# A change to a kernel

A Trainium2 kernel in raw Bass. Each change is traced through the code before it is run; then its result is given, and at the end why.

## The inputs

From the reference program:

~~~python
D_MODEL = 1024
BATCH = 1
SEQ = 512
DEPTH = 1
HEAD_DIM = 64
N_Q_HEADS = D_MODEL // HEAD_DIM
N_KV_HEADS = N_Q_HEADS // 4
D_CONV = D_MODEL
CONV_WIDTH = 3
WINDOW = 128
BLOCK = 128
D_FF = ((8 * D_MODEL // 3 + 127) // 128) * 128
EPS = 1e-6
SPLITS = [D_CONV, D_CONV, D_CONV,
          N_Q_HEADS * HEAD_DIM, N_KV_HEADS * HEAD_DIM, N_KV_HEADS * HEAD_DIM,
          D_MODEL, D_MODEL]
D_IN = sum(SPLITS)
kernel_name = "hybrid_gated_conv_swa_encoder_block"
_drawn_inputs = setup_inputs
def setup_inputs(seed: int = 0) -> dict:
    key = jax.random.key(seed)
    ks = jax.random.split(key, 16)
    nrm = jax.random.normal
    f32 = jnp.float32
    L, D = DEPTH, D_MODEL
    return {
        "x": nrm(ks[0], (BATCH, SEQ, D), f32),
        "c": nrm(ks[1], (BATCH, D), f32),
        "w_ada": nrm(ks[2], (L, D, 6 * D), f32) * (0.5 * D ** -0.5),
        "b_ada": nrm(ks[3], (L, 6 * D), f32) * 0.01,
        "norm1_gain": 1.0 + 0.02 * nrm(ks[4], (L, D), f32),
        "w_in": nrm(ks[5], (L, D, D_IN), f32) * D ** -0.5,
        "conv_w": nrm(ks[6], (L, CONV_WIDTH, D_CONV), f32) * CONV_WIDTH ** -0.5,
        "q_gain": 1.0 + 0.02 * nrm(ks[7], (L, HEAD_DIM), f32),
        "k_gain": 1.0 + 0.02 * nrm(ks[8], (L, HEAD_DIM), f32),
        "sink": 0.5 * nrm(ks[9], (L, N_Q_HEADS), f32),
        "w_o": nrm(ks[10], (L, D, D), f32) * D ** -0.5,
        "norm2_gain": 1.0 + 0.02 * nrm(ks[11], (L, D), f32),
        "w_up": nrm(ks[12], (L, D, 2 * D_FF), f32) * D ** -0.5,
        "ffn_conv_w": nrm(ks[13], (L, CONV_WIDTH, D_FF), f32) * CONV_WIDTH ** -0.5,
        "ffn_conv_b": 0.01 * nrm(ks[14], (L, D_FF), f32),
        "w_down": nrm(ks[15], (L, D_FF, D), f32) * D_FF ** -0.5,
    }
def setup_inputs(seed=0):
    import zlib
    import numpy as np
    out = dict(_drawn_inputs(seed))
    spreads = {}
    factors = {'b_ada': 4.606,
     'norm1_gain': 7.692,
     'q_gain': 200.0,
     'k_gain': 200.0,
     'sink': 8.0,
     'norm2_gain': 64.0,
     'ffn_conv_b': 200.0}
    for name, (base, spread) in spreads.items():
        noise = np.random.default_rng([zlib.crc32(name.encode()), seed]).standard_normal(out[name].shape)
        drawn = base * np.exp(spread * noise) if base else spread * noise
        out[name] = __import__('jax').numpy.asarray(drawn.astype(out[name].dtype))
    for name, factor in factors.items():
        out[name] = (out[name] * factor).astype(out[name].dtype)
    return out
~~~

## The kernel

This version passes the check below. Parts that the changes do not touch are left out, as marked.

~~~python
import concourse.bass as bass
from concourse import mybir
from contextlib import ExitStack
import numpy as np
class Tally:
    def __init__(self, eng, sem):
        self.eng, self.sem, self.n, self.turn = eng, sem, 0, 0
    def enter(self, i, per):
        self.start, self.per, self.turn = self.n, per, i * per
    def leave(self, turns):
        assert self.n - self.start == self.per, (self.n - self.start, self.per)
        self.n, self.turn = self.start + turns * self.per, 0
# ... lines 13 to 15 left out
    def link(self, ins):
        self.inc(ins)
        self.eng.wait_ge(self.sem, self.turn + self.n)
def encoder_block(nc, x, c, w_ada, b_ada, norm1_gain, w_in, conv_w, q_gain, k_gain, sink, w_o,
# ... lines 20 to 22 left out
    MUL, ADD, SUB, MAX = ALU.mult, ALU.add, ALU.subtract, ALU.max
    P = 128
    S, D = x.shape[1], x.shape[2]
    KT = D // P
    NB = S // P
    HD = q_gain.shape[1]
    H = D // HD
    KV = H // 4
    HG = H // KV
    FF = w_down.shape[1]
    FT = FF // P
    PC = 2 * P
    EPS = 1e-6
    BAND = 3 * P
    MASKED = -1e35
    GELU_C, GELU_S = 0.044715, float(np.sqrt(2 / np.pi))
    RS = 1.0 / np.sqrt(HD)
    COL_B, COL_C, COL_U, COL_Q = 0, D, 2 * D, 3 * D
    COL_K = 4 * D
    COL_V = COL_K + KV * HD
    COL_GA = COL_V + KV * HD
    COL_GB = COL_GA + D
    NM = 6
    P_MIX = 0
# ... lines 47 to 54 stand in the diff
    PA_FW, PA_FB = ROWS1, ROWS1 + 3 * FT
    ROWS2 = 4 * FT
    HT = KT // 2
    RING = 8
    def k_rows(w):
        return w[0].rearrange("(k p) n -> p k n", p=P)
    wi, wo, wu, wd = k_rows(w_in), k_rows(w_o), k_rows(w_up), k_rows(w_down)
    out_v = out[0].rearrange("(b p) n -> p b n", p=P)
    ctx = ExitStack()
    with ctx:
        def sb(name, shape, dt=fp32, into=ctx):
            return into.enter_context(nc.sbuf_tensor(name, shape, dt))
        def sem(name):
            return ctx.enter_context(nc.semaphore(name))
        sb("low_end", [P, 480])
        start = ExitStack()
        x_nat = sb("x_nat", [P, NB, D], into=start)
        ada0 = sb("ada0", [P, RING, 2, 2, PC], into=start)
        acc0 = sb("acc0", [P, 2 * PC], into=start)
        kv_hi = sb("kv_hi", [P, KT, 2 * PC], f32r, into=start)
        kv_lo = sb("kv_lo", [P, KT, 2 * PC], f32r, into=start)
        start.close()
        mixer = ExitStack()
        merged = sb("merged", [P, KT, S], into=mixer)
        k_st = sb("k_st", [P, 2, KV, S], f32r, into=mixer)
        q_st = sb("q_st", [P, HG, S], f32r, into=mixer)
# ... lines 81 to 85 left out
        ada = sb("ada", [P, 2, D], into=mixer)
        acc = sb("acc", [P, D], into=mixer)
        mixer.close()
        third = ExitStack()
        sb("third_below", [P, KT * S + 2 * KV * S], into=third)
# ... lines 91 to 95 left out
        g_hi = sb("g_hi", [P, FT, S], f32r, into=channel)
        g_lo = sb("g_lo", [P, FT, S], f32r, into=channel)
        channel.close()
        sb("union", [P, 2 * FT * S])
        h_hi = sb("h_hi", [P, KT, S], f32r)
        h_lo = sb("h_lo", [P, KT, S], f32r)
        xT = sb("xT", [P, KT, S])
        w_raw = sb("w_raw", [P, 2, 8, PC])
        w_hi = sb("w_hi", [P, 2, 2, 8, P], f32r)
        w_lo = sb("w_lo", [P, 2, 2, 8, P], f32r)
        par = sb("par", [P, ROWS1 + ROWS2])
        mod = sb("mod", [P, 6 * KT])
        amp = sb("amp", [P, 2, KT])
        c_act = sb("c_act", [P, 2, KT])
        ident = sb("ident", [P, P])
        ones = sb("ones", [P, P])
# ... lines 112 to 115 left out
        a_buf = sb("a_buf", [P, 2, S])
        b_buf = sb("b_buf", [P, 2, S])
        y_buf = sb("y_buf", [P, 2, S])
        pad_f = sb("pad_f", [P, 2 * (S + 2)])
        pad = [pad_f[:, u * (S + 2):(u + 1) * (S + 2)] for u in range(2)]
        hT = x_nat[:, :, :].rearrange("p b d -> p (b d)").rearrange("p (k n) -> p k n", n=S)
        kv_raw = [b_buf[:, 0, :], b_buf[:, 1, :], y_buf[:, 0, :], y_buf[:, 1, :]]
        spare = prob[:, :, :, :].rearrange("p i h j -> p (i h j)")
        k_sq = spare[:, 0:NB * PC]
        k_n = spare[:, NB * PC:3 * NB * PC].rearrange("p (b j o d) -> p b j o d", b=NB, j=KV, o=2)
        par_rows = w_raw[:, 1, :, :].rearrange("p k n -> p (k n)")
        bank = [ctx.enter_context(nc.psum_tensor(f"bank{i}", [P, S], fp32)) for i in range(8)]
        SC, TB, OB, MB = (2, 3), (4, 5), 6, 7
        par_in, sink_in = sem("par_in"), sem("sink_in")
        c_in = sem("c_in")
        x_in = [sem(f"x_in{b}") for b in range(NB)]
        ada0_in = [sem(f"ada0_in{k}") for k in range(RING)]
# ... lines 133 to 139 stand in the diff
        hi_ready = sem("hi_ready")
        lo_ready = sem("lo_ready")
        units_done = sem("units_done")
        par_t, par_c = sem("par_transposed"), sem("par_copied")
        c_t, c_th = sem("c_transposed"), sem("c_tanh")
        x_sq = sem("x_squared")
        x_rstd, xd_done, xr_done = sem("x_rstd"), sem("x_diag"), sem("x_rstd_spread")
        r_copy, xr_pool = sem("x_rstd_copied"), sem("x_normed_by_pool")
        ada_begun0 = sem("first_product")
        kvq_in = [sem(f"kvq_loaded{k}") for k in range(4)]
        kv_h, kv_l, q0_h, q0_l = sem("kv_high"), sem("kv_low"), sem("q_weights_high"), sem("q_weights_low")
# ... lines 151 to 175 left out
        t2_done, h2_h, h2_f = sem("h2_scaled"), sem("h2_high"), sem("h2_float")
        h2_ready, h2_ready_pool = sem("h2_ready"), sem("h2_ready_by_pool")
        a_free, b_free = sem("act_drained_ffn"), sem("dve_drained_ffn")
        conv_done, f_sq, z_done, f_th = sem("ffn_conv"), sem("ffn_squared"), sem("gelu_arg"), sem("gelu_tanh")
        ffn_tiles = sem("ffn_tiles")
        yt_done = sem("y_transposed")
        act_done, dve_done, pool_done = sem("act_steps"), sem("dve_steps"), sem("pool_steps")
        HS = S // 2
        WO_BANK = [2, 3, 0, 1, 4, 5]
        WO_HALVES = [(0, 6, 6), (0, 7, 7), (1, 6, 4), (1, 7, 5)]
# ... lines 186 to 189 left out
        def slot_of(n):
            return n % 2 if n < P_UP else 2 if n == P_UP else (n + 1) % 2
        def raw(n):
            return third_raw[:, :, :] if slot_of(n) == 2 else w_raw[:, slot_of(n), :, :]
# ... lines 194 to 211 left out
        def tb(f):
            return (a_buf, b_buf)[f % 4 // 2][:, f % 2, :]
        def at(i, per, n):
            return n if i is None else i * per + n
        TS = [[0, 1], [2, 3, 4], [5, 6, 7], [8, 9]]
# ... lines 217 to 228 left out
        ADA_TURN = (0, 2)
        GEMV_AT = {n + 1: n for n in range(KT)}
        def pv_slot(g, b):
            return TURN[g][b] + len(TS[b]) - 1
        def q_use(q, u):
            return (0, 2, 6, 10)[q] + u
        def ada_use(c, a):
            return (4, 8, 12, 14)[c] + a
        def act_drains(g, kind, u):
            return 6 * g + 2 * "CAG".index(kind) + u + 1
# ... lines 239 to 244 stand in the diff
            def load(i, per, n, src):
                if n == P_UP:
                    sp.wait_ge(s_done, KV * NB * HG)
                    sp.dma_start(raw(n), src).then_inc(third_in, 16)
# ... lines 249 to 255 stand in the diff
                    sp.dma_start(par_rows[rows:rows + n, 0:P],
                                 src.rearrange("a (f p) -> (a f) p", p=P)).then_inc(par_in, 16)
                    rows += n
                for r, src in enumerate((q_gain, k_gain)):
                    for a in range(2):
                        sp.dma_start(par_rows[rows + r:rows + r + 1, a * HD:(a + 1) * HD], src).then_inc(par_in, 16)
                sp.dma_start(par_rows[0:3 * FT, P:2 * P],
                             ffn_conv_w[0].rearrange("a (f p) -> (a f) p", p=P)).then_inc(par_in, 16)
                sp.dma_start(par_rows[3 * FT:4 * FT, P:2 * P],
                             ffn_conv_b.rearrange("a (f p) -> (a f) p", p=P)).then_inc(par_in, 16)
                sp.dma_start(sink_b[:, :], sink.to_broadcast([P, H])).then_inc(sink_in, 16)
            sp.dma_start(par_rows[0:KT, 0:P], c.rearrange("a (f p) -> (a f) p", p=P)).then_inc(c_in, 16)
            for b in range(NB):
                sp.dma_start(x_nat[:, b, :], x[0, b * P:(b + 1) * P, :]).then_inc(x_in[b], 16)
            def kvq(t):
                if t >= 4:
                    sp.wait_ge(kv_l, t - 3)
                rows = slice(t * P, (t + 1) * P)
                sp.dma_start(kv_raw[t % 4], w_in[0, rows, COL_K:COL_K + 2 * PC]).then_inc(kvq_in[t % 4], 16)
                sp.dma_start(w_raw[:, 0, t, :], w_in[0, rows, COL_Q:COL_Q + PC]).then_inc(kvq_in[t % 4], 16)
            def ada_tiles(i):
                by_tile = w_ada[0, :, 0:2 * D].rearrange("(k p) (s n) -> p k s n", p=P, s=2)
                for a in range(KT // 2):
                    n = i * (KT // 2) + a
                    if n >= RING:
                        sp.wait_ge(gemv_done, (KT - 1) * (i - 2) + 2 * a + 1)
                    for s in range(2):
                        sp.dma_start(ada0[:, n % RING, :, s, :],
                                     by_tile[:, 2 * a:2 * a + 2, s, i * PC:(i + 1) * PC]).then_inc(ada0_in[n % RING], 16)
# ... lines 285 to 292 left out
            sp.wait_ge(par_t, 2)
            COL = {"C": COL_C, "U": COL_U, "B": COL_B, "A": COL_GA, "Q": COL_Q, "G": COL_GB}
            def ada_load(c, k):
                if k == 0 and c:
                    sp.wait_ge(ada_done, c * (KT - 1) - 1)
                elif k == 1 and c:
                    sp.wait_ge(ada_done, c * (KT - 1))
                elif k == 2:
                    sp.wait_ge(ada_begun, c + 1)
                elif k > 2:
                    sp.wait_ge(ada_done, c * (KT - 1) + k - 2)
                else:
                    sp.wait_ge(kv_done, NB)
                sp.dma_start(ada[:, k % 2, :],
                             w_ada[0, k * P:(k + 1) * P, (c + 2) * D:(c + 3) * D]).then_inc(ada_in[k % 2], 16)
            for g in range(KV):
                for i, kind in enumerate(kinds(g)):
                    col = COL[kind] + (g + (kind == "Q")) * PC
                    load(None, 0, pair_of(g, i), wi[:, :, col:col + PC])
# ... lines 312 to 317 left out
            for n in range(D // PC):
                load(None, 0, P_WO + n, wo[:, :, n * PC:(n + 1) * PC])
                if n < 2:
                    ada_load(KV - 1, 4 + 2 * n)
                    ada_load(KV - 1, 5 + 2 * n)
            for n in range(2):
                load(None, 0, P_UP + n, wu[:, :, n * FF:n * FF + PC])
            with sp.Fori(2, FF // PC + 1) as j1:
                j = j1 - 1
                for n in range(2):
                    load(j - 1, 2, P_UP + n + 2, wu[:, :, bass.ds(j1 * PC + (n * FF - PC), PC)])
# ... lines 329 to 336 stand in the diff
            def low(i, per, n, units=(0, 1)):
                for u in units:
                    pool.wait_ge(hi_ready, at(i, 2 * per, 2 * n + u + 1))
                    pool.tensor_tensor(lo_of(n, u), raw(n)[:, :, u * P:(u + 1) * P],
                                       hi_of(n, u), SUB).then_inc(lo_ready, 1)
            def low_by_halves(n, u):
                pool.wait_ge(hi_ready, 2 * n + u + 1)
                for k in (slice(0, HT), slice(HT, KT)):
                    ins = pool.tensor_tensor(lo_of(n, u)[:, k, :], raw(n)[:, k, u * P:(u + 1) * P],
                                             hi_of(n, u)[:, k, :], SUB)
                ins.then_inc(lo_ready, 1)
            steps.link(pool.memset(ident[:, :], 0.0))
            pool.affine_select(out=ident[:, :], in_=ident[:, :], compare_op=ALU.not_equal, fill=1.0, base=0,
                               pattern=[[-1, P]], channel_multiplier=1).then_inc(const_done, 1)
            pool.memset(ones[:, :], 1.0).then_inc(const_done, 1)
# ... lines 352 to 354 left out
            steps.link(pool.affine_select(out=ndist[:, :], in_=ndist[:, :], compare_op=ALU.is_ge, fill=MASKED,
                                          base=2 * P, pattern=[[-1, BAND]], channel_multiplier=1))
            steps.link(pool.affine_select(out=ndist[:, :], in_=ndist[:, :], compare_op=ALU.is_ge, fill=MASKED,
                                          base=0, pattern=[[1, BAND]], channel_multiplier=-1))
            def start_low(t):
# ... lines 360 to 362 left out
                ins = pool.tensor_tensor(w_lo[:, 0, :, t, :], w_raw[:, 0, t, :].rearrange("p (u n) -> p u n", u=2),
                                         w_hi[:, 0, :, t, :], SUB)
                ins.then_inc(*((q0_l, 1) if t < KT - 1 else (lo_ready, 2)))
            pool.wait_ge(r_copy, 1)
            pool.wait_ge(xt_done, KT)
            for t in range(KT):
                pool.wait_ge(xt_out, t + 1)
                pool.tensor_tensor(hT[:, t, :], xT[:, t, :], a_buf[:, 0, :], MUL).then_inc(xr_pool, 1)
# ... lines 371 to 412 left out
        def _(act):
            steps = Tally(act, act_done)
            def high(i, per, n, units=(0, 1)):
# ... lines 416 to 418 left out
                else:
                    act.wait_ge(w_in_slot[slot_of(n)], at(i, 16 * per // 2, in_slot(n)))
                    before = n - 3 if n == P_UP + 1 else n - 2
                    if n >= 2:
                        act.wait_ge(units_done, at(i, 2 * per, 2 * before + 1 + units[-1]))
                for u in units:
                    act.activation(hi_of(n, u), raw(n)[:, :, u * P:(u + 1) * P],
                                   ACT.Copy).then_inc(hi_ready, 1)
# ... lines 427 to 437 left out
            def root(i, per, n, cols, src, dst):
                act.wait_ge(var_ready, at(i, per, n + 1))
                act.activation(st[:, dst, 0:cols], st[:, src, 0:cols], ACT.Sqrt).then_inc(root_ready, 1)
            def x_out(m):
                act.wait_ge(xt_done, m + 1)
                act.activation(xT[:, m, :], bank[m % 4][:, :], ACT.Copy).then_inc(xt_out, 1)
            def start_high(t):
                act.wait_ge(kvq_in[t % 4], 32 * (t // 4) + 32)
                act.activation(kv_hi[:, t, :], kv_raw[t % 4], ACT.Copy).then_inc(kv_h, 1)
# ... lines 447 to 473 left out
            act.activation(a_buf[:, 0, :], bank[4][:, :], ACT.Copy).then_inc(r_copy, 1)
            start_high(0)
            act.wait_ge(par_t, 2)
            for t, (r0, n) in enumerate(((0, ROWS1), (ROWS1, ROWS2))):
                act.activation(par[:, r0:r0 + n], bank[5][:, (t + 1) * P:(t + 1) * P + n], ACT.Copy).then_inc(par_c, 1)
# ... lines 479 to 489 left out
            def unit(n, u):
                act.wait_ge(units_done, 2 * n + u + 1)
            def query(q, u):
# ... lines 493 to 495 left out
                for o in range(2):
                    r = slice(o * HD, (o + 1) * HD)
                    act.activation(q_st[r, 2 * u + o, :], bank[u][r, :], ACT.Copy).then_inc(q_hi, 1)
# ... lines 499 to 503 left out
            for b in range(NB):
                act.wait_ge(kv_done, b + 1)
                act.activation(k_sq[:, b * PC:(b + 1) * PC], kv_bank(b)[:, 0:PC], ACT.Square).then_inc(kv_sq, 1)
# ... lines 507 to 510 left out
            for b in range(NB):
                act.wait_ge(kn_ready, b + 1)
                act.activation(v_st[:, b, :, 0, :], v_heads(b), ACT.Copy).then_inc(v_high, 1)
# ... lines 514 to 518 left out
            for g in range(KV):
                def conv_c(u):
                    unit(pair_of(g, 0), u)
                    act.wait_ge(mix_free, g * 2 + 1 + u)
                    act.activation(a_buf[:, u, :], bank[u][:, :], ACT.Copy).then_inc(g_act, 1)
# ... lines 524 to 536 left out
                def turned_high(ts):
                    for t in ts:
                        act.wait_ge(t_done, g * NT + (t + 1))
                        act.activation(pt_hi[:, t % 2, :], bank[TB[t % 2]][:, :], ACT.Copy).then_inc(pt_h, 1)
                def heads_low(b):
# ... lines 542 to 544 left out
                    for o in range(2):
                        act.activation(y_buf[o * HD:(o + 1) * HD, :, b * P:(b + 1) * P],
                                       bank[OB][HD:P, :].rearrange("p (u o q) -> p u o q", u=2, o=2)[:, :, o, :],
                                       ACT.Copy).then_inc(out_low, 1)
                def gate(kind, u):
# ... lines 550 to 554 left out
                    act.activation(b_buf[:, u, :], bank[u][:, :], ACT.Tanh, scale=0.5).then_inc(g_act, 1)
# ... lines 556 to 585 left out
            act.wait_ge(units_done, 2 * P_WO)
            for k in range(HT, KT):
                act.wait_ge(mix_free, k + 3)
                act.activation(h_hi[:, k, :], merged[:, k, :], ACT.Copy).then_inc(m_hi, 1)
            table_of_roots()
            for n in range(D // PC):
                high(None, 0, P_WO + n + (2 if n == D // PC - 1 else 1))
                if n == D // PC - 2:
                    high(None, 0, P_UP)
                for f in (2 * n, 2 * n + 1):
                    if f >= KT - 2:
                        continue
                    if f in (4, 5):
                        act.wait_ge(b_free, f - 3)
# ... lines 600 to 603 left out
                    act.activation(b_buf[:, f % 2, :], xT[:, f, :],
                                   ACT.Square).then_inc(a_free if f in (2, 3) else x2_sq, 1)
            def square_half(i):
# ... lines 607 to 609 left out
                act.activation(b_buf[:, f % 2, half(c)], xT[:, f, half(c)], ACT.Square).then_inc(sq_half, 1)
            def h2_high(m):
                c, f = m // KT, m % KT
                act.wait_ge(t2_done, m + 1)
                act.activation(h_hi[:, f, half(c)], tb(f)[:, half(c)], ACT.Identity,
                               bias=mod[:, 3 * KT + f:3 * KT + f + 1]).then_inc(h2_h, 1)
                if by_pool(m):
                    act.activation(tb(f)[:, half(c)], tb(f)[:, half(c)], ACT.Identity,
                                   bias=mod[:, 3 * KT + f:3 * KT + f + 1]).then_inc(h2_f, 1)
            square_half(0)
            square_half(1)
            root(None, 0, 2 + KV, 2, 1, 2)
            square_half(2)
            for m in range(2 * KT):
                h2_high(m)
                if m == 1:
# ... lines 626 to 631 stand in the diff
                    act.wait_ge(units_done, j * 4 + (U + u + 1))
                    act.activation(pad[u][:, 1:S + 1], bank[2 + u][:, :], ACT.Copy).then_inc(a_free, 1)
                high(j, 2, P_UP + 2)
                for u in range(2):
                    act.wait_ge(conv_done, j * 2 + (u + 1))
                    act.activation(b_buf[:, u, :], a_buf[:, u, :], ACT.Square).then_inc(f_sq, 1)
                for u in range(2):
                    act.wait_ge(z_done, j * 2 + (u + 1))
# ... lines 640 to 671 stand in the diff
                pe.matmul(dst, w_h, rhs_hi, start=first, stop=False)
                pe.matmul(dst, w_h, rhs_lo, start=False, stop=False)
                return pe.matmul(dst, w_l, rhs_hi, start=False, stop=last)
            pe.wait_ge(const_done, 1)
            pe.wait_ge(c_in, 16)
            pe.transpose(bank[5][:, 0:KT], par_rows[0:KT, 0:P], ident[0:KT, 0:KT]).then_inc(c_t, 1)
            for b in range(NB):
                pe.wait_ge(x_in[b], 16)
            for m in range(KT):
                if m >= 4:
                    pe.wait_ge(xt_out, m - 3)
                for b in range(NB):
                    mm = pe.transpose(bank[m % 4][:, b * P:(b + 1) * P], x_nat[:, b, m * P:(m + 1) * P], ident[:, :])
                mm.then_inc(xt_done, 1)
                if m == 3:
                    pe.wait_ge(const_done, 2)
                    pe.wait_ge(xd_done, NB)
                    pe.matmul(bank[4][:, :], ones[:, :], a_buf[:, 1, :], start=True, stop=True).then_inc(xr_done, 1)
            pe.wait_ge(par_in, 16 * 10)
            for t, n in enumerate((ROWS1, ROWS2)):
                pe.transpose(bank[5][:, (t + 1) * P:(t + 1) * P + n], par_rows[0:n, t * P:(t + 1) * P],
                             ident[0:n, 0:n]).then_inc(par_t, 1)
            def mod_turn(i):
                pe.wait_ge(gemv_done, (KT - 1) * (i + 1))
                for f in range(4):
                    mm = pe.transpose(bank[OB][:, f * P:(f + 1) * P], acc0[:, f * P:(f + 1) * P], ident[:, :])
                mm.then_inc(red_done, 1)
# ... lines 699 to 701 left out
            for t in range(KT):
                first, last = t == 0, t == KT - 1
                pe.wait_ge(h_h, t + 1)
                pe.wait_ge(*((q0_l, t + 1) if not last else (lo_ready, 2)))
# ... lines 706 to 709 left out
                for b in range(NB):
# ... lines 711 to 713 left out
                    tokens = slice(b * P, (b + 1) * P)
# ... lines 715 to 717 left out
                for u in range(2):
                    mm = pe.matmul(bank[u][:, :], w_hi[:, 0, u, t, :], h_lo[:, t, :], start=False, stop=last)
                    if last:
                        mm.then_inc(units_done, 1)
                for b in range(NB):
                    mm = pe.matmul(kv_bank(b), h_lo[:, t, b * P:(b + 1) * P], kv_hi[:, t, :], start=False, stop=last)
                    if last:
                        mm.then_inc(kv_done, 1)
            def three_k(n, u, ks):
                for k in ks:
                    mm = three(bank[u][:, :], w_hi[:, n % 2, u, k, :], w_lo[:, n % 2, u, k, :],
                               h_hi[:, k, :], h_lo[:, k, :], k == 0, k == KT - 1)
                return mm
            def query_turn(q, u):
# ... lines 732 to 734 left out
                for b in range(NB):
                    mm = pe.transpose(bank[MB][:, b * P:(b + 1) * P],
                                      merged[:, 2 * max(q, 1) + u, b * P:(b + 1) * P], ident[:, :])
                mm.then_inc(ssq_done, 1)
            def key_turn(j):
# ... lines 740 to 745 left out
                for b in range(NB):
                    mm = pe.transpose(bank[OB + j % 2][:, b * P:(b + 1) * P],
                                      k_n[:, b, j].rearrange("p o d -> p (o d)"), ident[:, :])
                mm.then_inc(kt_done, 1)
            def ada_turn(c, a):
                pe.wait_ge(ada_done, (c + 1) * (KT - 1))
                pe.wait_ge(m_free, ada_use(c, a))
                for f in range(HT):
                    mm = pe.transpose(bank[MB][:, f * P:(f + 1) * P],
                                      acc[:, (a * HT + f) * P:(a * HT + f + 1) * P], ident[:, :])
                mm.then_inc(mod_done, 1)
            for g in range(KV):
                def unit_waits(i, u):
                    pe.wait_ge(lo_ready, 2 * pair_of(g, i) + u + 1)
# ... lines 760 to 774 left out
                def unit_half(i, u, a):
                    mm = three_k(pair_of(g, i), u, range(4 * a, 4 * a + 4))
                    if a:
                        mm.then_inc(units_done, 1)
                def scores(b, hs):
                    j0, j1 = max(b - 1, 0) * P, min(b + 2, NB) * P
                    for h in hs:
# ... lines 782 to 785 left out
                        dst = bank[SC[h % 2]][:, 0:j1 - j0]
                        for p in range(2):
                            mm = pe.matmul(dst, q_st[:, h, b * P:(b + 1) * P],
                                           k_st[:, p, bass.ds(g, 1), j0:j1].rearrange("p a n -> p (a n)"),
                                           start=(p == 0), stop=(p == 1))
                        mm.then_inc(s_done, 1)
                def turn(b, i):
# ... lines 793 to 795 left out
                    for h in range(HG):
                        mm = pe.transpose(bank[TB[t % 2]][:, h * P:(h + 1) * P],
                                          prob[:, b % 2, h, i * P:(i + 1) * P], ident[:, :])
                    mm.then_inc(t_done, 1)
                def values(b, i):
# ... lines 801 to 807 left out
                    last = i == len(TS[b]) - 1
                    hi_lo = (bank[OB][:, :], v_st[:, kb, g], pt_hi[:, t % 2, :])
                    hi = (bank[OB][0:HD, :], v_st[:, kb, g, 0, :], pt_lo[:, t % 2, :])
                    for n, args in enumerate((hi, hi_lo) if last else (hi_lo, hi)):
                        mm = pe.matmul(*args, start=(i == 0 and n == 0), stop=(last and n == 1))
                    if last:
                        mm.then_inc(pv_done, 1)
# ... lines 815 to 850 left out
            def g_parts(k):
                return g_hi[:, k, :], g_lo[:, k, :]
            def pair(i, per, n, banks, rhs, kn=8, k_off=0, first=True, last=True, between=None):
                for u in range(2):
                    pe.wait_ge(lo_ready, at(i, 2 * per, 2 * n + u + 1))
                    for k in range(kn):
                        mm = tile_k(n, u, k, banks[u], rhs, k_off, first and k == 0, last and k == kn - 1)
                        if between and (u, k) == (1, 3):
                            between()
                    mm.then_inc(units_done, 1)
            pe.wait_ge(score_free, 2 + KV * NB * HG)
            pe.wait_ge(lo_ready, 2 * P_WO + 2)
            for k in range(KT):
                pe.wait_ge(*((m_lo, k + 1) if k < KT - 2 else (m_lo_dve, k + 3 - KT)))
                for u in range(2):
                    mm = tile_k(P_WO, u, k, WO_BANK[u], wo_parts, 0, k == 0, k == KT - 1)
                    if k == KT - 1:
                        mm.then_inc(units_done, 1)
# ... lines 869 to 873 left out
            def sum_turn(c):
                pe.wait_ge(sum_half, 2 * c + 2)
                for b in range(2):
                    mm = pe.transpose(bank[6 + c][:, b * P:(b + 1) * P],
                                      y_buf[:, 0, c * HS + b * P:c * HS + (b + 1) * P], ident[:, :])
                mm.then_inc(ss_done, 1)
            def spread(c):
                pe.wait_ge(diag_done, 2 * c + 2)
                pe.matmul(bank[1 - c][:, 0:HS], ones[:, :], y_buf[:, 1, half(c)], start=True,
                          stop=True).then_inc(r_done, 1)
            for i, (c, f, dst) in enumerate(WO_HALVES):
                if c == 1:
                    pe.wait_ge(b_free, 2)
                pe.wait_ge(lo_ready, 2 * P_WO + f + 1)
                for k in range(KT):
                    mm = tile_k(P_WO + f // 2, f % 2, k, dst, wo_parts, 0, k == 0, k == KT - 1, half(c))
# ... lines 890 to 893 left out
                mm.then_inc(units_done if c else wo_half, 1)
            pe.wait_ge(a_free, 2)
            pe.wait_ge(lo_ready, 2 * P_UP + 2)
            def up_half(n, dst, c, k):
                for u in range(2):
                    mm = tile_k(n, u, k, dst + u, h_parts, 0, k == 0, k == KT - 1, half(c))
                    if c == 1 and k == KT - 1:
                        mm.then_inc(units_done, 1)
            for k in range(KT):
# ... lines 903 to 906 left out
                if k == 4:
                    spread(1)
                if k == 1:
                    pe.wait_ge(x2_half, 4)
                    pe.wait_ge(lo_ready, 2 * (P_UP + 1) + 2)
                if k:
                    up_half(P_UP + 1, 4, 0, k - 1)
            up_half(P_UP + 1, 4, 0, KT - 1)
            for k in range(KT):
                pe.wait_ge(*h2_signal(KT + k))
# ... lines 917 to 951 stand in the diff
            def variance(cols, ss, scale):
                dve.tensor_scalar(st[:, 1, 0:cols], ss, scale, EPS, MUL, ADD).then_inc(var_ready, 1)
            def from_root(i, per, n, cols, dst, fold=1.0, signal=None):
                v, s, r, t = (st[:, m, 0:cols] for m in (1, 2, 3, 4))
                dve.wait_ge(root_ready, at(i, per, n + 1))
                steps.link(dve.reciprocal(r, s))
                steps.link(dve.scalar_tensor_tensor(t, v, -0.5 * fold, r, MUL, MUL))
                steps.link(dve.tensor_tensor(t, t, r, MUL))
                ins = dve.scalar_tensor_tensor(dst, t, 1.5 * fold, r, ADD, MUL)
                if signal:
                    ins.then_inc(signal, 1)
                else:
                    steps.link(ins)
            for u in range(2):
                dve.memset(pad_f[:, u * (S + 2):(u + 1) * (S + 2)], 0.0).then_inc(mix_free, 1)
            dve.wait_ge(const_done, 3)
            steps.link(dve.tensor_scalar(a_buf[:, 0, 0:BAND], ndist[:, :], -1.0, None, MUL))
            dve.tensor_tensor(ndist[:, :], ndist[:, :], a_buf[:, 0, 0:BAND], ALU.min).then_inc(dist_done, 1)
            dve.wait_ge(c_th, 1)
            steps.link(dve.scalar_tensor_tensor(c_act[:, 0, :], c_act[:, 1, :], 1.0, bank[5][:, 0:KT], ADD, MUL))
            steps.link(dve.tensor_scalar(c_act[:, 0, :], c_act[:, 0, :], 0.5, None, MUL))
            def gemv0(i, ks):
                for k in ks:
# ... lines 975 to 984 left out
                    dve.scalar_tensor_tensor(bank[MB][:, :] if k < KT - 1 else acc0[:, :],
                                             ada0[:, n % RING, k % 2].rearrange("p s n -> p (s n)"),
                                             c_act[:, 0, k:k + 1], bank[MB][:, :], MUL, ADD).then_inc(gemv_done, 1)
            def mods(i):
# ... lines 989 to 995 left out
                for u in range(2):
                    t = 2 * i + u
                    ins = dve.scalar_tensor_tensor(amp[:, 0, t:t + 1], sums[:, 1, u:u + 1], par[:, PA_G1 + t:PA_G1 + t + 1],
# ... lines 999 to 1003 left out
            dve.wait_ge(dve_done, steps.n)
# ... lines 1005 to 1031 left out
            def query_sums(q, u):
                dve.wait_ge(ssq_done, q * 2 + (u + 1))
                dve.wait_ge(var_ready, 2 + q)
                dve.tensor_reduce(st[:, 0, :].rearrange("p (b h) -> p b h", b=NB)[:, :, 2 * u:2 * u + 2],
                                  bank[MB][:, :].rearrange("p (b h d) -> p b h d", b=NB, h=2),
                                  AX.X, ADD).then_inc(m_free, 1)
# ... lines 1038 to 1042 left out
            def ada_sums(c, a):
                dve.wait_ge(mod_done, 2 * c + a + 1)
                dve.tensor_reduce(st[:, 7, a * HT:(a + 1) * HT],
                                  bank[MB][:, :].rearrange("p (f n) -> p f n", n=P), AX.X, ADD).then_inc(m_free, 1)
# ... lines 1047 to 1050 left out
            def gemv(c, k):
# ... lines 1052 to 1059 left out
                dve.scalar_tensor_tensor(acc[:, :], ada[:, k % 2, :], c_act[:, 0, k:k + 1], acc[:, :],
                                         MUL, ADD).then_inc(ada_done, 1)
# ... lines 1062 to 1087 left out
            for g in range(KV):
                def take(b, hs):
                    w = P * len(TS[b])
                    c0 = P if b == 0 else 0
                    for h in hs:
# ... lines 1093 to 1095 left out
                        dve.scalar_tensor_tensor(prob[:, b % 2, h, 0:w], bank[SC[h % 2]][:, 0:w], sm[:, 6, b, h:h + 1],
                                                 bias[:, h, c0:c0 + w], MUL, ADD).then_inc(score_free, 1)
# ... lines 1098 to 1114 left out
                def heads_out(b):
                    dve.wait_ge(out_low, g * (2 * NB) + (2 * b + 2))
                    for o in range(2):
                        dst = y_buf[o * HD:(o + 1) * HD, :, b * P:(b + 1) * P]
# ... lines 1119 to 1195 left out
            for f in range(KT - 1):
                if f < KT - 2:
                    dve.wait_ge(units_done, 2 * P_WO + f + 1)
                    dve.scalar_tensor_tensor(xT[:, f, :], bank[WO_BANK[f]][:, :], mod[:, 2 * KT + f:2 * KT + f + 1],
                                             xT[:, f, :], MUL, ADD).then_inc(b_free if f in (4, 5) else x2_done, 1)
                if f in (1, 3):
                    ada_sums(KV - 1, f // 2)
                if f >= 1:
                    g_ = f - 1
                    if g_ in (2, 3):
                        dve.wait_ge(a_free, g_ - 1)
# ... lines 1207 to 1209 left out
            def residual_half(i):
                c, f, src = WO_HALVES[i]
                if c == 0:
                    dve.wait_ge(wo_half, i + 1)
                else:
                    dve.wait_ge(units_done, 2 * P_WO + f + 1)
                dve.scalar_tensor_tensor(xT[:, f, half(c)], bank[src][:, half(c)], mod[:, 2 * KT + f:2 * KT + f + 1],
                                         xT[:, f, half(c)], MUL, ADD).then_inc(x2_half, 1)
            def sum_of(i):
# ... lines 1219 to 1224 left out
                dve.tensor_tensor(y_buf[:, 0, half(c)], y_buf[:, 0, half(c)], b_buf[:, f % 2, half(c)],
                                  ADD).then_inc(sum_half, 1)
# ... lines 1227 to 1237 left out
            def h2_scaled(m):
# ... lines 1239 to 1242 left out
                dve.scalar_tensor_tensor(tb(f)[:, half(c)], xT[:, f, half(c)], amp[:, 1, f:f + 1],
                                         bank[1 - c][:, 0:HS], MUL, MUL).then_inc(t2_done, 1)
            def h2_low(m):
                c, f = m // KT, m % KT
                dve.wait_ge(h2_h, m + 1)
                dve.scalar_tensor_tensor(h_lo[:, f, half(c)], tb(f)[:, half(c)],
                                         mod[:, 3 * KT + f:3 * KT + f + 1], h_hi[:, f, half(c)],
                                         ADD, SUB).then_inc(h2_ready, 1)
# ... lines 1251 to 1273 left out
            with dve.Fori(0, FF // PC) as j:
                steps.enter(j, STEPS_UP)
                for u in range(2):
                    def w(row):
                        return par[:, bass.ds(j * 2 + (row + u), 1)]
                    dve.wait_ge(a_free, j * 2 + (2 + u + 1))
                    steps.link(dve.tensor_scalar(a_buf[:, u, :], pad[u][:, 0:S], w(PA_FW), w(PA_FB), MUL, ADD))
                    steps.link(dve.scalar_tensor_tensor(a_buf[:, u, :], pad[u][:, 1:S + 1], w(PA_FW + FT),
                                                        a_buf[:, u, :], MUL, ADD))
                    dve.scalar_tensor_tensor(a_buf[:, u, :], pad[u][:, 2:S + 2], w(PA_FW + 2 * FT), a_buf[:, u, :],
                                             MUL, ADD).then_inc(conv_done, 1)
                for u in range(2):
                    dve.wait_ge(f_sq, j * 2 + (u + 1))
                    dve.scalar_tensor_tensor(b_buf[:, u, :], b_buf[:, u, :], 1.0 / GELU_C, a_buf[:, u, :],
                                             ADD, MUL).then_inc(z_done, 1)
                for u in range(2):
                    dve.wait_ge(f_th, j * 2 + (u + 1))
                    steps.link(dve.scalar_tensor_tensor(y_buf[:, u, :], b_buf[:, u, :], 1.0, a_buf[:, u, :], ADD, MUL))
                for u in range(2):
                    dve.wait_ge(units_done, j * 4 + (2 * P_UP + 2 + u + 1))
                    dve.scalar_tensor_tensor(y_buf[:, u, :], bank[4 + u][:, :], 0.5, y_buf[:, u, :],
                                             MUL, MUL).then_inc(b_free, 1)
                for u in range(2):
                    hi = g_hi[:, bass.ds(j * 2 + u, 1), :].rearrange("p a n -> p (a n)")
                    lo = g_lo[:, bass.ds(j * 2 + u, 1), :].rearrange("p a n -> p (a n)")
                    dve.wait_ge(b_free, j * 2 + (2 + u + 1))
# ... lines 1300 to 1314 stand in the diff
    if f == 1:
        ins = dve.tensor_tensor(y_buf[:, 0, :], b_buf[:, 0, :], b_buf[:, 1, :], ADD)
    else:
        dve.wait_ge(sum_done, f - 1)
        ins = dve.tensor_tensor(y_buf[:, 0, :], y_buf[:, 0, :], b_buf[:, f % 2, :], ADD)
    ins.then_inc(sum_done, 1)
_INS = ["x", "c", "w_ada", "b_ada", "norm1_gain", "w_in", "conv_w", "q_gain", "k_gain", "sink", "w_o",
        "norm2_gain", "w_up", "ffn_conv_w", "ffn_conv_b", "w_down"]
def kernel(**inputs):
    import numpy as _np
# ... lines 1325 to 1329 left out
    for name in _INS:
        a = _np.ascontiguousarray(inputs[name])
        arrays[f"in_{name}_dram"] = a
        args.append(nc.dram_tensor(f"in_{name}_dram", a.shape, _mybir.dt.from_np(a.dtype), kind="ExternalInput").ap())
    shape = inputs["x"].shape
    out = nc.dram_tensor("out_0_dram", shape, _mybir.dt.float32, kind="ExternalOutput").ap()
# ... lines 1336 to 1338 left out
~~~

## The check

Each version is built for the chip and then run in the instruction-level simulator with its race detector on. The run must end, and the outputs must be finite and agree with the reference within bounds. A version can fail by a data race, a semaphore race, a deadlock, NaN or inf, wrong values, a read of memory that it has not written, or a refusal by the build. The simulator fills memory that was never written with NaN and refuses most reads of bytes that still belong to an earlier tile.

## Change 1, to the kernel above

~~~diff
--- before.py
+++ after.py
@@ -47,8 +47,9 @@
     P_WO = P_MIX + NM * KV
     P_UP = P_WO + D // PC
     P_DOWN = P_UP + 2 * (FF // PC)
-    CH = [8, 8, FT - 16]
-    P_END = P_DOWN + len(CH) * (D // PC)
+    CH = [4, 4, 4, 4, 3, 3]
+    K0 = [sum(CH[:n]) for n in range(len(CH))]
+    P_END = P_DOWN + 2 * len(CH)
     PA_C, PA_B, PA_G1, PA_G2, PA_CW = 0, KT, 7 * KT, 8 * KT, 9 * KT
     PA_QG, PA_KG = 12 * KT, 12 * KT + 1
     ROWS1 = 12 * KT + 2
@@ -133,7 +134,10 @@
         ada_in = [sem(f"ada_in{k}") for k in range(2)]
         w_in_slot = [sem(f"w_loaded{s}") for s in range(2)]
         third_in = sem("third_loaded")
-        out_dma = [sem(f"out_stored{s}") for s in range(2)]
+        out_dma = sem("out_stored")
+        gate_diag, gate_done, gate_copied = sem("gate_diag"), sem("gate_spread"), sem("gate_copied")
+        x2_turned, x2_rows, down_done, out_ready = (sem("x2_turned"), sem("x2_rows"), sem("down_done"),
+                                                    sem("out_ready"))
         const_done = sem("const_done")
         dist_done = sem("dist_done")
         bias_done = sem("bias_done")
@@ -239,6 +243,12 @@
         def dve_drains(g, kind, u):
             return 4 * g + 2 * "UB".index(kind) + u + 1
         STEPS_UP = 8
+        DOWN_BANK = [(0, 1, 6, 7), (2, 3, 4, 5)]
+        def place(f):
+            p = f % 2 * 2 + f // 2
+            return slice(p * P, (p + 1) * P)
+        def out_row(b):
+            return (a_buf, y_buf)[b // 2][:, b % 2, :]
         block = ctx.enter_context(nc.Block())
         @block.sync
         def _(sp):
@@ -249,7 +259,8 @@
                     return
                 if n >= 2:
                     sp.wait_ge(lo_ready, at(i, 2 * per, 2 * n - 2))
-                sp.dma_start(raw(n)[:, 0:src.shape[1], :], src).then_inc(w_in_slot[slot_of(n)], 16)
+                dst = raw(n) if n < P_DOWN else raw(n).rearrange("p (k c) n -> p k (c n)", c=2)
+                sp.dma_start(dst[:, 0:src.shape[1], :], src).then_inc(w_in_slot[slot_of(n)], 16)
             def parameters():
                 rows = KT
                 for src, n in ((b_ada, 6 * KT), (norm1_gain, KT), (norm2_gain, KT), (conv_w[0], 3 * KT)):
@@ -329,8 +340,7 @@
             with sp.Fori(1, 3) as i1:
                 i = i1 - 1
                 for n in range(6):
-                    q, k0 = n // 3, 8 * (n % 3)
-                    load(i, 6, P_DOWN + n, wd[:, k0:k0 + CH[n % 3], bass.ds(i1 * (2 * PC) + (q - 2) * PC, PC)])
+                    load(i, 6, P_DOWN + n, wd[:, K0[n]:K0[n] + CH[n], bass.ds(i1 * S - S, S)])
         @block.gpsimd
         def _(pool):
             steps = Tally(pool, pool_done)
@@ -626,6 +636,11 @@
                     square_half(3)
                 if m == 4:
                     root(None, 0, 3 + KV, 2, 1, 2)
+            def rows_out(F):
+                act.wait_ge(x2_turned, 4 * F + 4)
+                for b in range(NB):
+                    act.activation(xT[:, 4 * F + b, :], bank[DOWN_BANK[F][b]][:, :], ACT.Copy).then_inc(x2_rows, 1)
+            rows_out(0)
             with act.Fori(0, FF // PC) as j:
                 U = 2 * P_UP
                 for u in range(2):
@@ -640,32 +655,24 @@
                     act.activation(b_buf[:, u, :], b_buf[:, u, :], ACT.Tanh,
                                    scale=GELU_C * GELU_S).then_inc(f_th, 1)
                 high(j, 2, P_UP + 3)
-            def store(q):
-                stage = stages[q % 2]
-                if q >= 2:
-                    act.wait_ge(out_dma[q % 2], 32)
-                for u in range(2):
-                    act.wait_ge(yt_done, 2 * q + u + 1)
-                    act.activation(stage[:, :, u * P:(u + 1) * P],
-                                   bank[4 + 2 * (q % 2) + u][:, :].rearrange("p (b n) -> p b n", b=NB),
-                                   ACT.Copy).then_inc(a_free, 1)
-                    act.wait_ge(a_free, 2 + 2 * FF // PC + 2 * q + u + 1)
-                    act.dma_start(out_v[:, :, q * PC + u * P:q * PC + (u + 1) * P],
-                                  stage[:, :, u * P:(u + 1) * P]).then_inc(out_dma[q % 2], 16)
-            stages = [b_buf[:, :, :].rearrange("p u s -> p (u s)").rearrange("p (b n) -> p b n", b=NB),
-                      pad_f[:, 0:2 * S].rearrange("p (b n) -> p b n", b=NB)]
+            def store(F):
+                for b in range(NB):
+                    act.wait_ge(out_ready, 4 * F + b + 1)
+                    act.dma_start(out_v[:, b, F * S:(F + 1) * S], out_row(b)).then_inc(out_dma, 16)
             for n in range(P_DOWN, P_END):
                 if n + 2 < P_END:
                     high(None, 0, n + 2)
-                if n == P_DOWN + 4:
+                if n == P_DOWN:
+                    act.wait_ge(conv_done, FT)
+                    for F in range(2):
+                        act.wait_ge(gate_done, F + 1)
+                        act.activation(pad_f[:, F * S:(F + 1) * S], bank[2 + F][:, :], ACT.Copy).then_inc(gate_copied, 1)
+                if n == P_DOWN + 1:
+                    rows_out(1)
+                if n == P_DOWN + 6:
                     store(0)
-                if n == P_DOWN + 6:
-                    store(1)
-                if n == P_DOWN + 10:
-                    store(2)
-            store(3)
-            for s in range(2):
-                act.wait_ge(out_dma[s], 64)
+            store(1)
+            act.wait_ge(out_dma, 16 * 2 * NB)
         @block.tensor
         def _(pe):
             def three(dst, w_h, w_l, rhs_hi, rhs_lo, first, last):
@@ -917,35 +924,57 @@
                 up_half(P_UP, 2, 1, k)
             for k in range(KT):
                 up_half(P_UP + 1, 4, 1, k)
+            def x2_rows_turn(F):
+                for b in range(NB):
+                    for f in range(4):
+                        mm = pe.transpose(bank[DOWN_BANK[F][b]][:, place(f)],
+                                          xT[:, 4 * F + f, b * P:(b + 1) * P], ident[:, :])
+                    mm.then_inc(x2_turned, 1)
+            pe.wait_ge(t2_done, 2 * KT)
+            x2_rows_turn(0)
             with pe.Fori(0, FF // PC - 1) as j:
                 pe.wait_ge(a_free, j * 2 + 4)
                 pair(j, 2, P_UP + 2, (2, 3), h_parts)
                 pe.wait_ge(b_free, j * 2 + 4)
                 pair(j, 2, P_UP + 3, (4, 5), h_parts)
-            def turn_out(i, q, u):
-                pe.wait_ge(ffn_tiles, i * 4 + (FT + 2 * q + u + 1))
-                pe.wait_ge(a_free, i * 4 + (2 + FT - 2 + 2 * q))
+            def down(F, cc):
+                n = P_DOWN + 6 * F + cc
+                pe.wait_ge(lo_ready, 2 * n)
+                def cols(w, t):
+                    return w[:, slot_of(n), :, 2 * t:2 * t + 2, :].rearrange("p u c n -> p u (c n)")
                 for b in range(NB):
-                    mm = pe.transpose(bank[4 + 2 * q + u][:, b * P:(b + 1) * P],
-                                      (a_buf, y_buf)[q][:, u, b * P:(b + 1) * P], ident[:, :])
-                mm.then_inc(yt_done, 1)
-            for i in range(2):
-                for q in range(2):
-                    for cc in range(3):
-                        if cc == 0:
-                            pe.wait_ge(ffn_tiles, i * 4 + (FT - 2 + 2 * q))
-                        if cc == 2:
-                            pe.wait_ge(ffn_tiles, FT)
-                        between = None
-                        if cc == 2:
-                            def between(i=i, q=q):
-                                turn_out(i, q, 0)
-                        elif cc == 0 and i + q:
-                            def between(i=i, q=q):
-                                turn_out(*((i, 0) if q else (i - 1, 1)), 1)
-                        pair(i, 6, P_DOWN + 3 * q + cc, (2 * q, 2 * q + 1), g_parts, kn=CH[cc], k_off=8 * cc,
-                             first=cc == 0, last=cc == 2, between=between)
-            turn_out(1, 1, 1)
+                    tokens = slice(b * P, (b + 1) * P)
+                    for t in range(CH[cc]):
+                        k = K0[cc] + t
+                        first, last = k == 0, k == FT - 1
+                        dst = bank[DOWN_BANK[F][b]][:, :].rearrange("p (u n) -> p u n", u=2)
+                        pe.matmul(dst, g_hi[:, k, tokens], cols(w_hi, t), start=first, stop=False)
+                        pe.matmul(dst, g_hi[:, k, tokens], cols(w_lo, t), start=False, stop=False)
+                        mm = pe.matmul(dst, g_lo[:, k, tokens], cols(w_hi, t), start=False, stop=last)
+                    if b == NB - 1:
+                        mm.then_inc(units_done, 2)
+                    elif last:
+                        mm.then_inc(down_done, 1)
+            for F in range(2):
+                for cc in range(len(CH)):
+                    if F == 0 and cc == 0:
+                        pe.wait_ge(x2_rows, NB)
+                        pe.wait_ge(ffn_tiles, FT - 2)
+                    if F == 0 and cc == len(CH) - 1:
+                        pe.wait_ge(ffn_tiles, FT)
+                    if F == 1 and cc == 0:
+                        pe.wait_ge(x2_rows, 2 * NB)
+                    down(F, cc)
+                    if (F, cc) == (0, 0):
+                        pe.wait_ge(a_free, 2 + FT)
+                        pe.wait_ge(gate_diag, 8)
+                        for h in range(2):
+                            pe.matmul(bank[2 + h][:, :], ones[:, :], a_buf[:, h, :], start=True,
+                                      stop=True).then_inc(gate_done, 1)
+                    if (F, cc) == (0, 1):
+                        pe.wait_ge(gate_copied, 2)
+                        pe.wait_ge(b_free, 2 + FT)
+                        x2_rows_turn(1)
         @block.vector
         def _(dve):
             steps = Tally(dve, dve_done)
@@ -1300,15 +1329,26 @@
                     steps.link(dve.tensor_scalar(hi, y_buf[:, u, :], 1.0, None, MUL))
                     dve.tensor_tensor(lo, y_buf[:, u, :], hi, SUB).then_inc(ffn_tiles, 1)
                 steps.leave(FF // PC)
-            with dve.Fori(0, 2) as i:
-                for q in range(2):
-                    for u in range(2):
-                        f = 2 * q + u
-                        dve.wait_ge(units_done, i * 12 + (2 * P_DOWN + 6 * q + 4 + u + 1))
-                        dve.scalar_tensor_tensor((a_buf, y_buf)[q][:, u, :], bank[2 * q + u][:, :],
-                                                 mod[:, bass.ds(i * 4 + (5 * KT + f), 1)],
-                                                 xT[:, bass.ds(i * 4 + f, 1), :].rearrange("p a n -> p (a n)"),
-                                                 MUL, ADD).then_inc(ffn_tiles, 1)
+            for F in range(2):
+                for f in range(4):
+                    dve.tensor_scalar(a_buf[:, F, place(f)], ident[:, :], mod[:, 5 * KT + 4 * F + f:5 * KT + 4 * F + f + 1],
+                                      None, MUL).then_inc(gate_diag, 1)
+            for F in range(2):
+                dve.wait_ge(gate_copied, F + 1)
+                dve.wait_ge(x2_rows, NB * (F + 1))
+                if F:
+                    dve.wait_ge(out_dma, 16 * NB)
+                for b in range(NB):
+                    if b < NB - 1:
+                        dve.wait_ge(down_done, (NB - 1) * F + b + 1)
+                    else:
+                        dve.wait_ge(units_done, 2 * (P_DOWN + 6 * F + 6))
+                    steps.link(dve.tensor_tensor(b_buf[:, b % 2, :], bank[DOWN_BANK[F][b]][:, :],
+                                                 pad_f[:, F * S:(F + 1) * S], MUL))
+                    out4, y4, x4 = (v.rearrange(r, u=2, c=2) for v, r in (
+                        (out_row(b), "p (c u n) -> p u c n"), (b_buf[:, b % 2, :], "p (u c n) -> p u c n"),
+                        (xT[:, 4 * F + b, :], "p (u c n) -> p u c n")))
+                    dve.tensor_tensor(out4, y4, x4, ADD).then_inc(out_ready, 1)
 def square_add(dve, f, sum_done, y_buf, b_buf, ADD):
     if f == 0:
         return
~~~

### Trace

1. Hunks in order.
 - Constants: `CH = [4, 4, 4, 4, 3, 3]`, new `K0`, `P_END = P_DOWN + 2 * len(CH)`.
 - Semaphores: one `out_dma`; new `gate_*`, `x2_turned`, `x2_rows`, `down_done`, `out_ready`.
 - Helpers `DOWN_BANK`, `place`, `out_row`.
 - `load`: destination view for n >= P_DOWN, plus the new `wd` slices.
 - ScalarE: `rows_out`, the gate copy into `pad_f`, the new `store`.
 - TensorE: `x2_rows_turn`, `down`, the gate spread in banks 2 and 3; `turn_out` and the `pair` calls leave.
 - VectorE: gate diagonals in `a_buf`, then a product in `b_buf` and a sum in `out_row(b)`.

2. Constants. FF = 2816, FT = 22, so CH sums to 22 and K0 = [0, 4, 8, 12, 16, 19]. P_END = P_DOWN + 12, against 3 * 4 = 12 before. P_DOWN = P_UP + 22. Tile numbering is unchanged.

3. Load shapes. `raw(n)` is [128, 8, 256]; the view `p k (c n)` is [128, 4, 512]. The source is [128, CH, 512] at column 0 for i1 = 1 and at 512 for i1 = 2. Raw row 2k+c holds columns c*256 and up of K-tile k. For CH = 3, rows 6 and 7 keep old finite data, and `cols` stops at row 5.

4. Does the matmul column order match the readers? `hi_of(n, u)` takes columns u*128 and up of every raw row, so w_hi[u, 2t+c] is output block 2c+u. `cols` gives (u, c, n), putting block f = 2c+u at bank position 2u+c. `place(f)` is `f % 2 * 2 + f // 2` = 2u+c. The gate diagonal and the x2 rows use the same `place`, and the last sum writes through "p (c u n) -> p u c n". The order agrees. The stationary operand is 128 tokens and the output is 512 fp32, one bank.

5. Accumulation. Each bank has one group, opened with `start=first` at k = 0 and closed at k = 21. F = 0 uses banks 0, 1, 6, 7; F = 1 uses 2, 3, 4, 5. No second group opens in a bank in between, so the zero-region rule of the Trainium skill's PSUM page is kept.

6. Are the weights of tile n ready when `down` reads them? The producers are ScalarE, `act.activation(hi_of(n, u), ...).then_inc(hi_ready, 1)`, and GpSimd, `pool.wait_ge(hi_ready, at(i, 2 * per, 2 * n + u + 1))` then `.then_inc(lo_ready, 1)`. Two increments per tile put lo_ready at 2n+1 after u = 0 and 2n+2 after u = 1. Other readers confirm the count: `pe.wait_ge(lo_ready, at(i, 2 * per, 2 * n + u + 1))` in `pair`, and `pe.wait_ge(lo_ready, 2 * P_UP + 2)` before tile P_UP. The loader reuses tile n-2's slot at `2 * n - 2` = 2(n-2)+2.
 The new line is `pe.wait_ge(lo_ready, 2 * n)`. That value is reached when tile n-1 is finished; it says nothing about tile n. Both halves of w_lo for n may be unwritten.

7. Does another wait cover it? First trip, n = P_DOWN: TensorE has also waited for `x2_rows` >= 4, which precedes the FFN loop, and `ffn_tiles` >= 20, which VectorE reaches after j = 9. ScalarE makes the high part of P_DOWN at j = 10 (`high(j, 2, P_UP + 2)` is P_UP + 22). GpSimd's low part follows that. `ffn_tiles` 20 depends on neither. Nothing printed orders them before the first `down`.

8. Second trip, n = P_DOWN + 1: before it come `a_free` >= 24 and `gate_diag` >= 8. ScalarE's last a_free at j = 10 precedes both high parts of that trip; `gate_diag` follows VectorE's j = 10 work, which needs `f_th`, issued before `high(j, 2, P_UP + 3)`. So that tile is not covered either.

9. Middle trip, n = P_DOWN + 2. ScalarE's `high` for it waits for `units_done` of P_DOWN, since it overwrites the same slot. TensorE goes on with P_DOWN + 1, then waits `gate_copied` >= 2, which ScalarE issues after `high(None, 0, P_DOWN + 2)`. That bounds the high part here, but the low part on GpSimd is unordered. At n = P_DOWN + 3 the wait is lo_ready >= 2(P_DOWN + 3), reached when P_DOWN + 2 is complete. `high(None, 0, P_DOWN + 3)` comes only after units_done for P_DOWN + 1, and TensorE reads w_hi and w_lo of that slot with no wait on them. The last tile, P_DOWN + 11, has the same gap. GpSimd and ScalarE writes thus race with TensorE reads in SBUF.

10. Could this instead be a hang? The waits are weaker than needed. `units_done` gains 2 per tile as before, so `high` advances. `down_done` reaches 3 and 6, matching `(NB - 1) * F + b + 1`. `units_done` reaches 2 * (P_DOWN + 6F + 6) after cc = 5. `store(0)` follows `high` of P_DOWN + 8, which needs the first F = 1 tile; that needs `x2_rows` 8 from `rows_out(1)`, issued earlier. No cycle appears.

11. Gate and row buffers. The spread writes banks 2 and 3 after `a_free` >= 24, the last up drains. `pad_f` is overwritten after `conv_done` >= FT, its last VectorE read. `x2_rows_turn(1)` writes banks 2 to 5 after `gate_copied` 2 and `b_free` 24. `rows_out(1)` overwrites xT after all 16 transposes are signalled. VectorE overwrites `a_buf` after `gate_copied`, which follows the spread's read.

12. Output side. `out_row` is reused for F = 1 after `out_dma` >= 64, all four stores of F = 0 in full. The final wait, 128, equals 8 stores of 16. The product in `b_buf` is linked before the sum reads it. VectorE takes one PSUM input there, `pad_f` being SBUF, so the operands are legal. These places close.

13. `x2_rows_turn(0)` overwrites banks 0, 1, 6, 7 after `t2_done` 16, which covers VectorE's last read of the spread banks. The earlier readers of 6 and 7 stand partly in omitted lines; the verdict does not rest on them.

14. Weighing: the one fault is `pe.wait_ge(lo_ready, 2 * n)`, one tile short. The missing order exists on every schedule and a race detector should meet it at the first down tile or soon after. Wrong values could follow from stale weights, but rank behind the race. The forecast is a data race on `w_lo` and `w_hi` between TensorE and GpSimd or ScalarE.

Verdict before the run: it fails with a data race (chance of passing: 3 in 100).

### Result

The version failed with a data race.

~~~text
RaceCondition: Single-core race (core 0)
READ(w_hi) without proper synchronization with prior op WRITE(w_hi) which is Activation instruction #544, but this READ is only synchronized with Activation instructions through #541.
Prior Instruction I-1514 : ACT Activation wait:S[units_done]>=R[Activation_tmp_1504] out=[dt.float32r@w_hi_set+2048:[[4096, 128], [1, 1024]]] in=[dt.float32@w_raw_set+2048:[[4096, 128], [256, 8], [1, 128]], 0, 1, 0] func=ActivationFunctionType.Copy  update:S[hi_ready]++1
Current Instruction I-4439 :  PE Matmult wait:S[lo_ready]>=100 out=[dt.float32@bank0_set:[[512, 128], [1, 512]]] in=[dt.float32r@w_hi_set+2048:[[4096, 128], [1024, 2], [1, 256]], dt.float32r@g_hi_set:[[11264, 128], [1, 128]]] start_tensor_calc=True stop_tensor_calc=False tile_size=(128, 128) tile_position=(0, 0) 
~~~

## Trying a fix

Steps 6 and 7 found it. The PE `Matmult` waits `lo_ready` >= 100, which is 2 * n for n = P_DOWN = 50, so tile 49 satisfies it. Activation #544 then still writes slot 1 of `w_hi`. Both halves of tile 50 need 102.

~~~diff
--- before.py
+++ after.py
@@ -940,5 +940,5 @@
             def down(F, cc):
                 n = P_DOWN + 6 * F + cc
-                pe.wait_ge(lo_ready, 2 * n)
+                pe.wait_ge(lo_ready, 2 * n + 2)
                 def cols(w, t):
                     return w[:, slot_of(n), :, 2 * t:2 * t + 2, :].rearrange("p u c n -> p u (c n)")
~~~

At 2 * n + 2, GpSimd has finished both low halves of tile n, and each followed its high half on ScalarE, so both weight buffers are ordered for every down tile. The stronger wait could close a cycle, but `high` of tile n needs only `units_done` of tile n - 2, which TensorE signals earlier. The last tile is counted in full. A second fault in the new output path, or in a left-out GpSimd line, is the remaining risk. Chance of passing: 86 in 100.

The patched version passed the check.

The pass confirms that the wait one tile short was the fault. The patch cures it: every matmul takes columns of both halves through `cols`, so the wait for the whole tile gives up only that the first product could start before `w_lo` is written. In the simulator no other printed place needed mending. That GpSimd makes the low halves of the down tiles in tile order rests on left-out calls of `low`. The forecast's "needs only `units_done`" is too narrow: `high` also waits for `w_in_slot`, and in ScalarE's program order later tiles stand behind the waits on `gate_done`, `x2_turned` and `out_ready`. TensorE's part in each of these comes before the down tile concerned, so no cycle closes. The patched version was not run on a chip.

## Why change 1 failed

The deciding rule comes from the code's counts: a wait on `lo_ready` covers a tile only from the value that its own second half brings. The removed `pair` calls had waited for 2n+u+1 before each half. The Trainium skill's overview says that engines run in parallel and synchronize only through semaphores, so a chip could read old or half-written weights (not run).

The trace in hindsight. The forecast was right. Steps 6 and 7 decided it and hold: the count of two per tile, and the lack of cover from `x2_rows` and `ffn_tiles`. Step 11 gives an incomplete reason for `a_buf`: for F = 0 VectorE waits only for `gate_copied` >= 1, which does not follow the second spread's read of `a_buf[:, 1, :]`. That row is first overwritten at b = 1, after `down_done` >= 2, which TensorE signals after both spreads. The message confirms the first down tile and the ScalarE write of `w_hi`; the GpSimd race on `w_lo` that the trace also names is likely but unreported. The pass of the patched version settles, for the simulator alone, the block order of step 4, the absence of a hang in step 10 and the buffer reuse of steps 11 to 13. Step 13 left the earlier readers of banks 6 and 7 to omitted lines.

To carry over. When a per-half wait such as 2n+u+1 is merged into one wait per tile, compute the count that the producer has reached once tile n itself is complete, and compare the new threshold with it. A lower threshold is safe only where another wait covers what is missing, for every tile.
